# A change to a kernel

A Trainium2 kernel in raw Bass. Each change is traced through the code before it is run; then its result is given, and at the end why.

## The inputs

From the reference program:

~~~python
D_MODEL = 2048
BATCH = 1
SEQ = 256
DEPTH = 2
N_A = DEPTH // 2
N_B = DEPTH - N_A
DA_HEADS = 8
DA_HEAD_DIM = 128
DA_ROT = DA_HEAD_DIM // 4
DA_QKV = 3 * DA_HEADS * 2 * DA_HEAD_DIM
MLA_HEADS = 16
Q_LORA = 384
KV_LORA = 512
QK_NOPE = 128
QK_ROPE = 64
V_DIM = 128
D_FF = 4 * D_MODEL
ROPE_THETA = 500000.0
Q_BLOCK = 128
NORM_EPS = 1e-6
SUBLN_EPS = 1e-5
kernel_name = "yoco_diffattn_mla_hybrid"
_drawn_inputs = setup_inputs
def setup_inputs(seed: int = 0) -> dict:
    key = jax.random.key(seed)
    ks = jax.random.split(key, 24)
    f32 = jnp.float32
    def w(k, shape, fan_in):
        return jax.random.normal(k, shape, f32) * (fan_in ** -0.5)
    def gain(k, shape):
        return 1.0 + 0.02 * jax.random.normal(k, shape, f32)
    return {
        "x": jax.random.normal(ks[0], (BATCH, SEQ, D_MODEL), f32),
        "positions": jnp.broadcast_to(jnp.arange(SEQ, dtype=jnp.int32), (BATCH, SEQ)),
        "a_norm_g": gain(ks[1], (N_A, D_MODEL)),
        "a_w_qkv": w(ks[2], (N_A, D_MODEL, DA_QKV), D_MODEL),
        "a_lambda": 0.1 * jax.random.normal(ks[3], (N_A, 4, DA_HEAD_DIM), f32),
        "a_subln_g": gain(ks[4], (N_A, 2 * DA_HEAD_DIM)),
        "a_w_o": w(ks[5], (N_A, DA_HEADS * 2 * DA_HEAD_DIM, D_MODEL), DA_HEADS * 2 * DA_HEAD_DIM),
        "kv_in_norm_g": gain(ks[6], (D_MODEL,)),
        "w_dkv": w(ks[7], (D_MODEL, KV_LORA + QK_ROPE), D_MODEL),
        "kv_norm_g": gain(ks[8], (KV_LORA,)),
        "w_ukv": w(ks[9], (KV_LORA, MLA_HEADS * (QK_NOPE + V_DIM)), KV_LORA),
        "b_norm_g": gain(ks[10], (N_B, D_MODEL)),
        "b_w_dq": w(ks[11], (N_B, D_MODEL, Q_LORA), D_MODEL),
        "b_q_norm_g": gain(ks[12], (N_B, Q_LORA)),
        "b_w_uq": w(ks[13], (N_B, Q_LORA, MLA_HEADS * (QK_NOPE + QK_ROPE)), Q_LORA),
        "b_w_o": w(ks[14], (N_B, MLA_HEADS * V_DIM, D_MODEL), MLA_HEADS * V_DIM),
        "mlp_norm_g": gain(ks[15], (DEPTH, D_MODEL)),
        "w_up": w(ks[16], (DEPTH, D_MODEL, D_FF), D_MODEL),
        "w_down": w(ks[17], (DEPTH, D_FF, D_MODEL), D_FF),
        "final_norm_g": gain(ks[18], (D_MODEL,)),
    }
def setup_inputs(seed=0):
    import zlib
    import numpy as np
    out = dict(_drawn_inputs(seed))
    spreads = {}
    factors = {'a_subln_g': 4.101,
     'kv_in_norm_g': 8.0,
     'kv_norm_g': 8.0,
     'b_norm_g': 8.0,
     'b_q_norm_g': 8.0,
     'mlp_norm_g': 2.714,
     'final_norm_g': 2.868}
    for name, (base, spread) in spreads.items():
        noise = np.random.default_rng([zlib.crc32(name.encode()), seed]).standard_normal(out[name].shape)
        drawn = base * np.exp(spread * noise) if base else spread * noise
        out[name] = __import__('jax').numpy.asarray(drawn.astype(out[name].dtype))
    for name, factor in factors.items():
        out[name] = (out[name] * factor).astype(out[name].dtype)
    return out
~~~

## The kernel

This version passes the check below. Parts that the changes do not touch are left out, as marked.

~~~python
from contextlib import ExitStack
import concourse.bass as bass
import numpy as np
from concourse import mybir
F32 = mybir.dt.float32
F32R = mybir.dt.float32r
I32 = mybir.dt.int32
ALU = mybir.AluOpType
ACT = mybir.ActivationFunctionType
AX = mybir.AxisListType
P = 128
SEQ, D = 256, 2048
TT = SEQ // P
KC = D // P
NB = 512
DFF = 4 * D
DA_HEADS, DA_DIM, DA_ROT = 8, 128, 32
# ... lines 18 to 24 left out
KEYS = P + 2 * P
DA_PAIRS = DA_HEADS // 2
# ... lines 27 to 31 left out
B_QKV = 0
B_WO = B_QKV + 3 * DA_PAIRS
# ... lines 34 to 36 left out
B_MLA = B_RQ + 1
# ... lines 38 to 71 left out
def trunk(nc, x, positions, a_w_qkv, a_lambda, a_w_o, w_dkv, w_ukv, b_w_dq, b_w_uq, b_w_o, w_up, w_down,
# ... lines 73 to 81 left out
    with ExitStack() as ctx:
# ... lines 83 to 90 left out
        opB = sb("opB", [P, KC, 2, SEQ], F32R)
# ... lines 92 to 94 left out
        stage = sb("stage", [P, TT, NB])
# ... lines 96 to 98 left out
        q_first = sb("q_first", [P, 4, P])
# ... lines 100 to 105 left out
        prob = sb("prob", [P, 4, KEYS])
        attn = sb("attn", [P, 2, KEYS])
        attnT = sb("attnT", [P, 2, KEYS])
        attnT_hl = sb("attnT_hl", [P, 2, 2, KEYS], F32R)
        o_sb = sb("o_sb", [P, 2, TT, 2 * DA_DIM])
        up_sq = o_sb[:].rearrange("p a t n -> p (a t n)").rearrange("p (t n) -> p t n", t=TT)
        v_mla = o_sb[:].rearrange("p a t n -> p (a t n)").rearrange("p (t n) -> p t n", t=TT)
# ... lines 113 to 141 left out
        ors = sb("ors", [P, 4])
        q_hi, q_lo = (q_parts[:, i, :].rearrange("p (h t) -> p h t", h=4) for i in range(2))
        qr = v_hl[:, 0].rearrange("p t (h n) -> p (t h) n", h=2)
        rope_ab = [junk[:, i, :].rearrange("p (t h w) -> p t h w", t=TT, h=4) for i in range(2)]
        weightsT = [attnT, attn]
        k_hi, k_lo = k_parts[:, 0], k_parts[:, 1]
        kr_hi, kr_lo = attnT_hl[:, 0, 0, 0:SEQ], attnT_hl[:, 1, 0, 0:SEQ]
        latents = prob[:].rearrange("p m k -> p (m k)")[:, 0:TT * (ROPE + Q_LORA)].rearrange("p (t n) -> p t n", t=TT)
        g_low = stage[:].rearrange("p t n -> p (t n)")
        g_high = prob[:].rearrange("p m k -> p (m k)")[:, 0:D // 2]
# ... lines 152 to 157 stand in the diff
        trig = prob[:, 0, :].rearrange("p (s w) -> p s w", s=2)[:, :, 0:TT * 48].rearrange(
            "p s (t f) -> p s t f", t=TT)
        turns = prob[:, 1, :].rearrange("p (s w) -> p s w", s=2)[:, :, 0:TT * 48].rearrange(
            "p s (t f) -> p s t f", t=TT)
        turns_lo = prob[:, 2, :].rearrange("p (s w) -> p s w", s=2)[:, :, 0:TT * 48].rearrange(
            "p s (t f) -> p s t f", t=TT)
        turns_hi = sb("turns_hi", [P, 2, TT, 48], F32R)
        acc = [psum(f"acc{s}", [P, 2, NB]) for s in range(2)]
        sides = psum("side", [P, 4, NB])
        side = [sides[:, i, :] for i in range(4)]
# ... lines 168 to 202 left out
        roped = sem("roped")
        qkT_done = sem("qkT_done")
        qkT_ready = sem("qkT_ready")
        qkT_lo = sem("qkT_lo")
# ... lines 207 to 229 left out
        o_ready = [sem("o_ready0"), sem("o_ready1")]
        oT_done = sem("oT_done")
        opB_hi = sem("opB_hi")
        opB_lo = sem("opB_lo")
# ... lines 234 to 333 left out
        def _(pool):
# ... lines 335 to 348 left out
            def sub_norm(p):
                pool.wait_ge(oms_ready, p + 1)
                nc.gpsimd.tensor_tensor(ors[:], oms[:], neg_half[:], ALU.pow).then_inc(ors_ready, 1)
# ... lines 352 to 362 left out
        def _(pe):
            mm, tr = nc.tensor.matmul, nc.tensor.transpose
# ... lines 365 to 383 left out
            def two_halves(b, hf, s, op, first=False, last=False, uses=0):
                for t in range(TT):
                    for h in range(2):
                        pe.wait_ge(lo_ready, 8 * b + hf + h + 1)
                        for c in range(2):
                            start, end = first and h == 0 and c == 0, last and h == 1 and c == 1
# ... lines 390 to 396 left out
                            done = mm(o, a_lo, whi[:, place, :], start=False, stop=end)
                            if end and t == 0:
# ... lines 399 to 402 left out
            def block_tok(b, s, uses, buf, n=NB, ready=None, aside=None, urgent=False):
                for hf in range(8):
                    if ready:
                        ready(hf)
                    if urgent and hf in (0, 6):
                        two_halves(b, hf, s, chunks_of(buf, 2 * hf, 4), first=hf == 0, last=hf == 6, uses=uses)
                    elif not (urgent and hf in (1, 7)):
                        half_tok(b, hf, s, chunks_of(buf, 2 * hf), n, first=hf == 0, last=hf == 7, uses=uses)
                    if aside and hf in aside:
                        aside[hf]()
            def x_sum_squares():
                pe.wait_ge(x_sums, 5)
                for t in range(TT):
                    done = mm(side[3][:, t:t + 1], sum_sb[:, P * t:P * t + P], ones[:, 0:1], start=True, stop=True)
                done.then_inc(xstat, 1)
            def keep_busy(n):
                for _ in range(n):
                    mm(side[2][:, 0:P], junk[:, 0, 0:P], junk[:, 0, 0:P], start=True, stop=True)
# ... lines 421 to 444 left out
            def transpose_qk(i, b0):
                pe.wait_ge(roped, i + 1)
                for hh in range(4):
                    for t in range(TT):
                        done = tr(side[b0 + hh // 2][:, SEQ * (hh % 2) + P * t:SEQ * (hh % 2) + P * t + P],
                                  stage[:, t, P * hh:P * hh + P], ident[:])
                done.then_inc(qkT_done, 1)
# ... lines 452 to 458 stand in the diff
                    o = side[m][:, P:KEYS]
                    mm(o, q_hi[:, m, :], k_hi[:, m, :], start=True, stop=False)
                    mm(o, q_hi[:, m, :], k_lo[:, m, :], start=False, stop=False)
                    mm(o, q_lo[:, m, :], k_hi[:, m, :], start=False, stop=True).then_inc(scores_done, 1)
            def transpose_attn(heads_before, b0, masks):
                pe.wait_ge(masked, masks)
                for h in range(2):
                    pe.wait_ge(attn_ready, 2 * heads_before + 2 * h + 2)
# ... lines 467 to 476 stand in the diff
                    a_hi, a_lo = attnT_hl[:, 0, h, :], attnT_hl[:, 1, h, :]
                    for t, parts in enumerate((((0, 0),), ((P, 0), (2 * P, 1)))):
                        o = side[h][:, SEQ * t:SEQ * t + SEQ]
                        for k, (q0, kt) in enumerate(parts):
                            keys = slice(q0, q0 + P)
                            mm(o, a_hi[:, keys], v_hl[:, 0, kt, cols], start=k == 0, stop=False)
                            mm(o, a_hi[:, keys], v_hl[:, 1, kt, cols], start=False, stop=False)
                            done = mm(o, a_lo[:, keys], v_hl[:, 0, kt, cols], start=False, stop=k == len(parts) - 1)
                    done.then_inc(pv_done, 1)
            def transpose_o(p):
                for h in range(2):
# ... lines 488 to 494 stand in the diff
                return lambda hf: pe.wait_ge(xT_lo, 4 * (first + hf // 2) + 4)
            def qkv(p, first):
                b = B_QKV + 3 * p
                prev = None if first else p - 1
                if first:
                    first_chunks()
                    for hf in range(FIRST // 2, 6):
                        pe.wait_ge(xT_lo, 2 * hf + 2)
                        half_tok(b, hf, 0, chunks_of(opA, 2 * hf))
                    pe.wait_ge(xT_lo, KC)
                    two_halves(b, 6, 0, chunks_of(opA, 12, 4), last=True)
                else:
# ... lines 507 to 519 stand in the diff
                qkv(p, False)
            last = DA_PAIRS - 1
            block_tok(B_WO, 1, U_WO[1], opB, ready=lambda hf: pe.wait_ge(opB_lo, 2 * hf + 2), aside={
                2: lambda: transpose_attn(2 * last, 2, 4 * last + 4),
                3: lambda: da_values(last, 4 * last + 4),
                4: lambda: transpose_o(last)})
            def out_proj(b0, uses):
                for j in range(1, JB):
                    s = (j + 1) % 2
                    block_tok(b0 + j, s, uses[s] + j // 2, opB)
            out_proj(B_WO, U_WO)
            def last_block(b, s, uses, other_uses):
                for hf in range(4):
                    half_tok(b, hf, s, chunks_of(opB, 2 * hf), first=hf == 0, uses=uses, by_tile=hf == 0)
                def products(o, t, hf, cols, alone, end):
                    pe.wait_ge(lo_ready, 8 * b + hf + 1)
                    for c in range(2):
                        a_hi, a_lo = (opB[:, 2 * hf + c, i, P * t:P * t + P] for i in range(2))
# ... lines 538 to 540 left out
                        done = mm(o, a_lo, w_hi, start=False, stop=end and c == 1)
                    if end:
# ... lines 543 to 550 left out
            def mlp(l, v_in):
# ... lines 552 to 561 left out
                with pe.Fori(0, QUARTERS - 1) as q:
                    with pe.Fori(0, JB // 2) as i:
                        for k in range(2):
                            block_tok(B_MLP[l] + 2 * JB * q + JB + 2 * i + k, 1 - k, u[1 - k] + U_QUARTER * q + U_UP + i, opB,
# ... lines 566 to 568 left out
                for j in range(JB):
# ... lines 570 to 574 left out
                    block_tok(B_MLP[l] + 2 * JB * q + JB + j, s, u[s] + U_QUARTER * q + U_UP + j // 2, opB,
                              ready=hidden_ready(q))
            mlp(0, V_WO)
            def transpose_ckv():
                pe.wait_ge(ckv_ready, TT)
                for k in range(2):
                    for cc in range(2):
                        for t in range(TT):
                            col = P * (2 * k + cc)
                            done = tr(side[k][:, SEQ * cc + P * t:SEQ * cc + P * t + P], stage[:, t, col:col + P], ident[:])
# ... lines 585 to 587 left out
            def transpose_cq():
# ... lines 589 to 593 left out
                pe.wait_ge(roped, 2 * DA_PAIRS + 1)
# ... lines 595 to 613 left out
            def transpose_qr(g):
                pe.wait_ge(roped, 2 * DA_PAIRS + 2 + g)
# ... lines 616 to 621 left out
                done.then_inc(qkT_done, 1)
            def mla_scores(g, pr):
# ... lines 624 to 626 left out
                if g:
                    pe.wait_ge(opB_lo, 4 * DA_PAIRS + 2 * (g - 1) + pr + 1)
# ... lines 629 to 658 left out
            def mla_group(g):
                b, prev = B_MLA + g, g - 1
# ... lines 661 to 692 left out
            def heads_ready(hf):
                pe.wait_ge(opB_lo, 4 * DA_PAIRS + hf + 1)
# ... lines 695 to 707 left out
        def _(act):
# ... lines 709 to 734 left out
            def body(b, asides=None, kind=None, nxt=None, end=11):
                for hf in range(3, end):
                    if hf < 8:
                        split(b, hf, kind)
                    else:
                        split(b + 1, hf - 8, nxt)
                    if asides and hf in asides:
                        asides[hf]()
# ... lines 743 to 751 left out
            def x_hi(v, gain):
                act.wait_ge(x_turns, v - JB + 1)
                c = JB * (v % JB)
                if gain is None:
                    fn(opA[:, c:c + 4, 0, :], x_turned, ACT.Copy).then_inc(xT_hi, 4)
                    return
                for k in range(4):
                    fn(opA[:, c + k, 0, :], x_turned[:, k, :], ACT.Copy,
# ... lines 760 to 769 left out
            def x_first_chunk(c):
                fn(opA[:, c, 0, :], xT[:, c, :] if c else x0, ACT.Copy,
# ... lines 772 to 781 left out
            def first_split(c, done):
# ... lines 783 to 786 left out
                fn(whi[:, c, :], raw[:, c // 4, c % 4, :], ACT.Copy).then_inc(done, 1)
            act.dma_start(raw[:, 0, 0, :], W_QKV[:, 0, 0:NB]).then_inc(chunk_in[0], 16)
            act.wait_ge(const_ready, 1)
            fn(rope_a[:, 0, 0, 0:4], neg_half[:], ACT.Copy)
# ... lines 791 to 800 left out
            def drain_scaled(b, s, dst, scale, n=NB):
                act.wait_ge(bank0_done, b + 1)
                for t in range(TT):
                    if t:
                        used(b)
                    fn(dst(t), acc[s][:, t, 0:n], ACT.Copy, scale=scale(t)).then_inc(drained[s], 1)
            def drain_qkv(b, s, dst, i=None):
                act.wait_ge(rs_ready, 1)
                if i is not None and not (isinstance(i, int) and i == 0):
                    act.wait_ge(qkT_done, i)
                drain_scaled(b, s, lambda t: dst[:, t, :], lambda t: rs[:, 0, t:t + 1])
            def drain_v(b):
                act.wait_ge(bank0_done, b + 1)
                for t in range(TT):
                    if t:
                        used(b)
# ... lines 817 to 826 stand in the diff
                fn(k_hi, both(2), ACT.Copy).then_inc(qkT_ready, 1)
            def exps(maps_before, maps, banks, scale):
                for m in maps:
                    act.wait_ge(bias_ready, maps_before + m + 1)
                    for t, (c0, c1) in enumerate(((0, P), (P, KEYS))):
                        done = fn(prob[:, banks[m], c0:c1], prob[:, banks[m], c0:c1], ACT.Exp, scale=scale,
                                  bias=bias[:, banks[m], t:t + 1], accum_out=rowsum[:, banks[m], t:t + 1])
                    done.then_inc(exp_done, 1)
            def copy_attnT(heads_before, b0, dst):
                for h in range(2):
                    act.wait_ge(attnT_done, heads_before + h + 1)
                    fn(dst[:, h, :], side[b0 + h][:, 0:KEYS], ACT.Copy).then_inc(attnT_ready, 1)
            def o_squares(p):
                for h in range(2):
                    act.wait_ge(pv_done, 2 * p + h + 1)
                    for t in range(TT):
                        done = fn(junk[:, h, SEQ * t:SEQ * t + SEQ], side[h][:, SEQ * t:SEQ * t + SEQ], ACT.Square,
                                  accum_out=oss[:, 2 * h + t:2 * h + t + 1])
                done.then_inc(oss_ready, 1)
# ... lines 846 to 859 stand in the diff
                pv = None if first else p - 1
                def squares_after_x(c, i):
                    x_first(c)
                    x_first_squares(i)
                if first:
                    x_first(4)
# ... lines 866 to 873 left out
                    split(b + 1, 0)
                    x_first_squares(0)
                    split(b + 1, 1)
                else:
                    body(b, end=10)
                    drain_qkv(b, 0, stage, 2 * p)
# ... lines 880 to 900 stand in the diff
                drain_v(b + 2)
                split(b + 3, 2)
                exps(4 * p, (2, 3), (0, 1, 2, 3), DA_SCALE)
            qkv(0, True)
            act.wait_ge(gains_ready, 1)
            with act.Fori(1, DA_PAIRS) as p:
                qkv(p, False)
            last = DA_PAIRS - 1
# ... lines 909 to 915 stand in the diff
                    s = (j + 1) % 2
                    body(b0 + j, {6: lambda: x_hi(v0 + j - 1, gain)})
                    x_squares(v0 + j, s, uses[s] + j // 2 + 1)
            out_proj(B_WO, U_WO, V_WO, G_MLP[0])
            def mlp(l, v_in, v_out, nxt, squares_from):
                u = U_MLP[l]
                def hid_high(q, j):
                    act.wait_ge(sqT_done, JB * (QUARTERS * l + q) + j + 1)
                    fn(opB[:, 4 * j:4 * j + 4, 0, :], sqT, ACT.Copy).then_inc(hid_hi, 1)
                def drain_up(q, j):
                    used(B_MLP[l] + 2 * JB * q + j)
                    fn(up_sq, acc[(j + 1) % 2][:], ACT.Copy).then_inc(drained[(j + 1) % 2], 2)
                def up(q, first=None):
                    for j in range(JB):
                        body(B_MLP[l] + 2 * JB * q + j, {6: lambda: hid_high(q, j - 1)} if j else first)
                        drain_up(q, j)
                up(0, {6: lambda: x_hi(v_in + JB - 1, G_MLP[l])})
                with act.Fori(0, QUARTERS - 1) as q:
                    for j in range(JB):
                        body(B_MLP[l] + 2 * JB * q + JB + j, None if j else {6: lambda: hid_high(q, JB - 1)})
                    up(q + 1)
                q = QUARTERS - 1
                for j in range(JB):
                    s = (j + 1) % 2
                    asides = {} if j else {6: lambda: hid_high(q, JB - 1)}
                    if v_out is not None and j:
                        asides[6] = lambda: x_hi(v_out + j - 1, None)
# ... lines 943 to 945 left out
                    else:
                        body(B_MLP[l] + 2 * JB * q + JB + j, asides, nxt=nxt if j == JB - 1 else None)
# ... lines 948 to 959 left out
            def latent(k, b, s, dst, n, c0):
                act.wait_ge(rs_ready, 3)
                used(b)
                for t in range(TT):
                    fn(dst[:, t, 0:n], acc[s][:, t, 0:n], ACT.Copy, scale=rs[:, 2, t:t + 1]).then_inc(drained[s], 1)
# ... lines 965 to 970 left out
            def ckv_scaled():
                act.wait_ge(lat_rs, 1)
                for t in range(TT):
                    fn(stage[:, t, :], stage[:, t, :], ACT.Copy, scale=lrs[:, 0, t:t + 1]).then_inc(ckv_ready, 1)
            def latent_hi(buf, c0, n, bank, gain, done_at):
                act.wait_ge(latT_done, done_at)
                for c in range(n):
                    b, col = bank(c)
                    fn(buf[:, c0 + c, 0, :], b[:, col:col + SEQ], ACT.Copy,
# ... lines 980 to 986 left out
            fn(kr_hi, side[2][:, 0:SEQ], ACT.Copy).then_inc(krT_ready, 1)
            latent_hi(opA, 0, 3, lambda c: (side[3], SEQ * c) if c < 2 else (side[2], SEQ), G_Q, 3)
            def mla_keys(g):
# ... lines 990 to 993 left out
                fn(k_hi, keys, ACT.Copy).then_inc(k_ready, 1)
                fn(k_first[:], keys[:, :, 0:P], ACT.Copy).then_inc(k_ready, 1)
            def mla_queries(g):
                act.wait_ge(pe_halves, 8 * (B_MLA + g) + 4)
                queries = acc[0][:].rearrange("p b (h t) -> p (b h) t", h=2)
                fn(q_hi, queries[:, :, P:SEQ], ACT.Copy).then_inc(q_ready, 1)
                fn(q_first[:], queries[:, :, 0:P], ACT.Copy).then_inc(q_ready, 1)
            def mla_v(g):
                act.wait_ge(pe_halves, 8 * (B_MLA + g) + 8)
                fn(v_mla, acc[0][:], ACT.Copy).then_inc(drained[0], 2)
            def mla_qr(g):
                act.wait_ge(qkT_done, 2 * DA_PAIRS + g + 1)
                for k in range(2):
                    half = slice(ROPE * k, ROPE * k + ROPE)
                    fn(qr[half, k::2, :], side[2][half, :].rearrange("p (h t) -> p h t", h=2),
                       ACT.Copy).then_inc(qr_hi, 1)
# ... lines 1010 to 1017 left out
            def mla_weightsT(g, pr):
                for k in range(2):
                    act.wait_ge(attnT_done, DA_HEADS + 4 * g + 2 * pr + k + 1)
                    fn(weightsT[pr][:, k, :], side[2 * pr + k][:, 0:KEYS], ACT.Copy).then_inc(attnT_ready, 1)
            def mla_hi(g, pr):
                act.wait_ge(pv_done, DA_HEADS + 2 * g + pr + 1)
                c = 4 * g + 2 * pr
                fn(opB[:, c:c + 2, 0, :], side[3 * pr][:].rearrange("p (h t) -> p h t", h=2),
                   ACT.Copy).then_inc(opB_hi, 1)
            def mla_group(g, nxt):
                b, prev = B_MLA + g, g - 1
# ... lines 1029 to 1063 left out
            act.wait_ge(opB_lo, 4 * DA_PAIRS + MLA_PAIRS)
# ... lines 1065 to 1068 left out
            for t in range(TT):
# ... lines 1070 to 1072 left out
                fn(y, y, ACT.Copy, scale=rs[:, 4, t:t + 1]).then_inc(y2_ready, 1)
# ... lines 1074 to 1080 left out
        def _(dve):
            tt_, ts_, stt = nc.vector.tensor_tensor, nc.vector.tensor_scalar, nc.vector.scalar_tensor_tensor
# ... lines 1083 to 1100 left out
            def body(b, asides=None, kind=None, nxt=None, end=11):
                for hf in range(3, end):
                    if hf < 8:
                        split(b, hf, kind)
                    else:
                        split(b + 1, hf - 8, nxt)
                    if asides and hf in asides:
                        asides[hf]()
            def used(b):
                dve.wait_ge(pe_halves, 8 * b + 8)
            def turn(dest, src, tokens):
                for a in tokens:
                    for c in range(4):
                        rows, cols = (slice(32 * k, 32 * k + 32) for k in (a, c))
                        done = nc.vector.transpose(
                            dest[cols].rearrange("p f (t n) -> p f t n", t=TT)[:, :, :, rows],
                            src[rows].rearrange("p t (f n) -> p f t n", f=4)[:, :, :, cols])
                return done
# ... lines 1119 to 1124 left out
            def x_lo(v, gain):
                dve.wait_ge(x_turns, v - JB + 1)
                c = JB * (v % JB)
                if gain is None:
                    dve.wait_ge(xT_hi, 4 * v + 4)
                    tt_(opA[:, c:c + 4, 1, :], x_turned, opA[:, c:c + 4, 0, :].bitcast(F32),
                        ALU.subtract).then_inc(xT_lo, 4)
                    return
                for k in range(4):
                    dve.wait_ge(xT_hi, 4 * v + k + 1)
                    stt(out=opA[:, c + k, 1, :], in0=x_turned[:, k, :], scalar=gains[:, gain + c + k:gain + c + k + 1],
                        in1=opA[:, c + k, 0, :].bitcast(F32), op0=ALU.mult, op1=ALU.subtract).then_inc(xT_lo, 1)
# ... lines 1137 to 1139 left out
            def stream_stats(t, squared):
# ... lines 1141 to 1143 left out
                ts_(xms2[:, t, :], xms[:, t, :], 1.0 / D, EPS, ALU.mult, ALU.add).then_inc(xstat, 1)
# ... lines 1145 to 1152 left out
            def angles():
                dve.wait_ge(small_in, 48)
                tt_(lam_rows[:, 0:4:2, :], lam_rows[:, 0:4:2, :], lam_rows[:, 1:4:2, :], ALU.mult).then_inc(lam_step, 1)
# ... lines 1156 to 1180 left out
            def start_lambda():
                dve.wait_ge(lam_step, 3)
                tt_(lam_s[:, 4:5], lam_s[:, 3:4], lam_s[:, 2:3], ALU.subtract).then_inc(lam_step, 1)
                dve.wait_ge(lam_step, 4)
                ts_(lam_s[:, 5:6], lam_s[:, 4:5], LAM_INIT, None, ALU.subtract).then_inc(lam_step, 1)
                dve.wait_ge(tables_ready, 4)
            neg_lam = lam_s[:, 5:6]
            def other_gains():
                ts_(gains[:, G_SUB:G_END], gains[:, G_SUB:G_END], 1.0 - LAM_INIT, None, ALU.mult).then_inc(gains_ready, 1)
            def x_first_chunk(c):
                dve.wait_ge(xT_hi, c + 1)
                stt(out=opA[:, c, 1, :], in0=xT[:, c, :] if c else x0, scalar=gains[:, G_A + c:G_A + c + 1],
                    in1=opA[:, c, 0, :].bitcast(F32), op0=ALU.mult, op1=ALU.subtract).then_inc(xT_lo, 1)
# ... lines 1194 to 1196 left out
            def x_first_sum(i):
                quads = [xT[:, 4 * c:4 * c + 4, :].rearrange("p c t -> p (c t)") for c in (1, 2, 3, 0)]
                dve.wait_ge(xsq, 2 * i + 2)
                if i == 1:
                    tt_(sum_sb[:], quads[0], quads[1], ALU.add).then_inc(x_sums, 1)
                else:
                    dve.wait_ge(x_sums, i - 1)
                    tt_(sum_sb[:], sum_sb[:], quads[i], ALU.add).then_inc(x_sums, 1)
            def x_fold_sums():
                for k, n in enumerate((2 * SEQ, SEQ)):
                    dve.wait_ge(x_sums, 3 + k)
                    tt_(sum_sb[:, 0:n], sum_sb[:, 0:n], sum_sb[:, n:2 * n], ALU.add).then_inc(x_sums, 1)
            def first_stats():
                dve.wait_ge(xstat, 1)
                ts_(xms2[:, 0, :], side[3][:, 0:TT], 1.0 / D, EPS, ALU.mult, ALU.add).then_inc(xstat, 1)
            def first_split(c, ready, done):
                dve.wait_ge(ready, c // 2 + 1)
                tt_(wlo[:, c, :], raw[:, c // 4, c % 4, :], whi[:, c, :].bitcast(F32), ALU.subtract).then_inc(done, 1)
# ... lines 1215 to 1221 left out
            def rotate(view, cos, sin, heads, width, i, dest=None):
                h = width // 2
                def b(tab, c0, c1):
                    return tab[:, :, c0:c1].unsqueeze(2).to_broadcast([P, TT, heads, c1 - c0])
# ... lines 1226 to 1229 left out
                tt_(a, view, b(cos, 0, width), ALU.mult).then_inc(rope_parts, 1)
                tt_(c[:, :, :, 0:h], view[:, :, :, h:width], b(sin, 0, h), ALU.mult).then_inc(rope_parts, 1)
                tt_(c[:, :, :, h:width], view[:, :, :, 0:h], b(sin, h, width), ALU.mult).then_inc(rope_parts, 1)
                dve.wait_ge(rope_parts, 3 * i + 3)
                if dest is None:
                    tt_(view, a, c, ALU.add).then_inc(roped, 1)
                else:
                    shape = [P, TT, 2, width]
                    tt_(dest.rearrange("p t (h w) -> p t h w", h=2), a.to_broadcast(shape), c.to_broadcast(shape),
                        ALU.add).then_inc(roped, 1)
            def rope_qk(p, k):
                dve.wait_ge(drained[k], (4 if k == 0 else 2) * p + 2)
                if not (isinstance(p, int) and p == 0 and k == 0):
                    dve.wait_ge(roped, 2 * p + k)
                rotate(stage[:].rearrange("p t (h w) -> p t h w", w=DA_DIM)[:, :, :, 0:DA_ROT], cosA, sinA, 4,
                       DA_ROT, 2 * p + k)
            def softmax_bias(maps_before, m, bank, scale):
                dve.wait_ge(scores_done, maps_before + m + 1)
                tt_(prob[:, m, :], bank[:, 0:KEYS], mask[:], ALU.add).then_inc(masked, 1)
                dve.wait_ge(masked, maps_before + m + 1)
                nc.vector.tensor_reduce(nmax[:, m, 0:1], prob[:, m, 0:P], AX.X, ALU.max)
                nc.vector.tensor_reduce(nmax[:, m, 1:2], prob[:, m, P:KEYS], AX.X, ALU.max).then_inc(maxed, 1)
                dve.wait_ge(maxed, maps_before + m + 1)
# ... lines 1253 to 1261 stand in the diff
            def da_attnT_lo(p):
                for h in range(2):
                    dve.wait_ge(attnT_ready, 2 * p + h + 1)
                    tt_(attnT_hl[:, 1, h, :], side[2 + h][:, 0:KEYS], attnT_hl[:, 0, h, :].bitcast(F32),
                        ALU.subtract).then_inc(attnT_lo, 1)
            def v_lo(p, t):
                dve.wait_ge(v_hi, TT * p + t + 1)
                stt(out=v_hl[:, 1, t, :], in0=acc[0][:, t, :], scalar=rs[:, 0, t:t + 1],
                    in1=v_hl[:, 0, t, :].bitcast(F32), op0=ALU.mult, op1=ALU.subtract).then_inc(drained[0], 1)
            def da_softmax(p, maps):
                for m in maps:
                    softmax_bias(4 * p, m, side[m], DA_SCALE)
            def da_weights(p):
# ... lines 1275 to 1277 left out
                ts_(rneg[:], rinv[:], neg_lam, None, ALU.mult).then_inc(rneg_ready, 1)
                tiles = [(h, t, c0, c1) for h in range(2) for t, (c0, c1) in enumerate(((0, P), (P, KEYS)))]
                for h, t, c0, c1 in tiles:
                    ts_(prob[:, 2 * h, c0:c1], prob[:, 2 * h, c0:c1], rinv[:, 2 * h, t:t + 1], None,
                        ALU.mult).then_inc(half_attn, 1)
                dve.wait_ge(rneg_ready, p + 1)
                for k, (h, t, c0, c1) in enumerate(tiles):
                    dve.wait_ge(half_attn, 4 * p + k + 1)
                    stt(out=attn[:, h, c0:c1], in0=prob[:, 2 * h + 1, c0:c1], scalar=rneg[:, 2 * h + 1, t:t + 1],
                        in1=prob[:, 2 * h, c0:c1], op0=ALU.mult, op1=ALU.add).then_inc(attn_ready, 1)
            def o_means(p):
                dve.wait_ge(oss_ready, p + 1)
                ts_(oms[:], oss[:], 1.0 / (2 * DA_DIM), SUB_EPS, ALU.mult, ALU.add).then_inc(oms_ready, 1)
# ... lines 1291 to 1304 stand in the diff
            def qkv(p, first):
                b = B_QKV + 3 * p
                pv = None if first else p - 1
                def last_sum():
                    x_first_sum(3)
                    x_fold_sums()
# ... lines 1311 to 1319 left out
                    last_sum()
                else:
                    body(b, {4: lambda: da_weights(pv)}, end=10)
                    rope_qk(p, 0)
                    split(b + 1, 2)
                def lambda_and_rope():
# ... lines 1326 to 1344 stand in the diff
                    da_softmax(p, (3,))
                asides.update({6: lambda: k_low(p), 8: lambda: da_softmax(p, (0, 1)), 9: softmax_and_values})
                body(b + 2, asides, end=10)
                v_lo(p, 1)
                split(b + 3, 2)
            qkv(0, True)
            with dve.Fori(1, DA_PAIRS) as p:
                qkv(p, False)
            last = DA_PAIRS - 1
            def mean_and_scale():
# ... lines 1355 to 1361 stand in the diff
                for t in range(TT):
                    tt_(xs[:, t, cols], acc[s][:, t, :], xs[:, t, cols], ALU.add).then_inc(drained[s], 1)
            def out_proj(b0, uses, v0, gain):
                add_product(b0, 1, uses[1], slice(0, NB))
                x_turn(v0, (0,), 1, 2 * (uses[1] + 1))
                for j in range(1, JB):
                    s = (j + 1) % 2
                    body(b0 + j, x_turned_over(v0 + j - 1, gain, 1 - s, 2 * (uses[1 - s] + (j - 1) // 2 + 1)))
                    add_product(b0 + j, s, uses[s] + j // 2, slice(NB * j, NB * j + NB))
                    x_turn(v0 + j, (0,), s, 2 * (uses[s] + j // 2 + 1))
            out_proj(B_WO, U_WO, V_WO, G_MLP[0])
            def g_columns(j):
                return (g_low if j < 2 else g_high)[:, NB * (j % 2):NB * (j % 2) + NB]
            def mlp(l, v_in, v_out, nxt):
                u = U_MLP[l]
                def square_up(q, j):
                    s = (j + 1) % 2
                    dve.wait_ge(drained[s], 2 * (u[s] + U_QUARTER * q + j // 2 + 1))
                    stt(out=up_sq, in0=up_sq, scalar=0.0, in1=up_sq, op0=ALU.max, op1=ALU.mult).then_inc(sq_done, 1)
                def up_turn(q, j, tokens):
                    dve.wait_ge(sq_done, JB * (QUARTERS * l + q) + j + 1)
                    done = turn(sqT, up_sq, tokens)
                    if 3 in tokens:
                        done.then_inc(sqT_done, 1)
                def hid_low(q, j):
# ... lines 1387 to 1389 left out
                    tt_(opB[:, 4 * j:4 * j + 4, 1, :], sqT, opB[:, 4 * j:4 * j + 4, 0, :].bitcast(F32),
                        ALU.subtract).then_inc(hid_lo, 2)
                def turned(q, j):
                    return {3: lambda: up_turn(q, j, (0, 1)), 4: lambda: up_turn(q, j, (2, 3)), 5: lambda: hid_low(q, j)}
                def up(q, first=None):
                    for j in range(JB):
                        body(B_MLP[l] + 2 * JB * q + j, turned(q, j - 1) if j else first)
                        square_up(q, j)
                def with_norm_weight(j):
                    dve.wait_ge(g_out_in, 32)
                    for t in range(TT):
                        dve.wait_ge(xsq, 2 * (V_MLP1 + j) + t + 1)
                        y = xs[:, t, NB * j:NB * j + NB]
                        tt_(y, y, g_columns(j), ALU.mult).then_inc(xg_ready, 1)
                def add_scaled(b, s, prior, cols):
# ... lines 1405 to 1407 left out
                    for t in range(TT):
                        stt(out=xs[:, t, cols], in0=acc[s][:, t, :], scalar=rs[:, 2 * l + 1, t:t + 1],
                            in1=xs[:, t, cols], op0=ALU.mult, op1=ALU.add).then_inc(drained[s], 1)
                up(0, {**x_turned_over(v_in + JB - 1, G_MLP[l], 0, 2 * u[0]), 7: lambda: stream_stats(2 * l + 1, True)})
                with dve.Fori(0, QUARTERS - 1) as q:
                    for j in range(JB):
                        b, s = B_MLP[l] + 2 * JB * q + JB + j, (j + 1) % 2
                        body(b, None if j else turned(q, JB - 1))
# ... lines 1416 to 1418 left out
                for j in range(JB):
                    b, s = B_MLP[l] + 2 * JB * q + JB + j, (j + 1) % 2
                    asides = {} if j else turned(q, JB - 1)
                    if v_out is not None and j:
                        asides = x_turned_over(v_out + j - 1, None, 1 - s,
# ... lines 1424 to 1437 left out
            def latent_stats(k, width):
                dve.wait_ge(lat_ss, 2 * k + 2)
                ts_(lms[:, k, :], lss[:, k, :], 1.0 / width, EPS, ALU.mult, ALU.add).then_inc(lat_ms, 1)
            def latent_lo(buf, c0, n, bank, before, gain):
                for c in range(n):
                    dve.wait_ge(latT_hi, before + min(n, 2 * (c // 2) + 2))
                    b, col = bank(c)
                    stt(out=buf[:, c0 + c, 1, :], in0=b[:, col:col + SEQ], scalar=gains[:, gain + c:gain + c + 1],
                        in1=buf[:, c0 + c, 0, :].bitcast(F32), op0=ALU.mult, op1=ALU.subtract).then_inc(latT_lo, 1)
# ... lines 1447 to 1452 left out
            dve.wait_ge(roped, 2 * DA_PAIRS)
# ... lines 1454 to 1457 left out
            tt_(kr_lo, side[2][:, 0:SEQ], kr_hi.bitcast(F32), ALU.subtract).then_inc(krT_ready, 1)
            def score_scales():
                dve.wait_ge(lat_rs, 2)
                for k, scale in enumerate((MLA_SCALE, -MLA_SCALE)):
                    ts_(q_scale[:, k, :], lrs[:, 1, :], scale, None, ALU.mult).then_inc(q_scaled, 1)
                dve.wait_ge(q_scaled, 2)
            def mla_rope(g):
                dve.wait_ge(pe_halves, 8 * (B_MLA + g) + 6)
                dve.wait_ge(roped, 2 * DA_PAIRS + 1 + g)
# ... lines 1467 to 1471 left out
                tt_(a, view, b(cosB, 0, ROPE), ALU.mult).then_inc(rope_sums, 1)
                tt_(c[:, :, :, 0:h], view[:, :, :, h:ROPE], b(sinB, 0, h), ALU.mult).then_inc(rope_sums, 1)
                tt_(c[:, :, :, h:ROPE], view[:, :, :, 0:h], b(sinB, h, ROPE), ALU.mult).then_inc(drained[1], 2)
                dve.wait_ge(rope_sums, 2 * g + 2)
                dve.wait_ge(drained[1], 2 * (U_MLA[1] + 2 * g + 1) + 2)
                tt_(stage[:, :, 0:4 * ROPE].rearrange("p t (h w) -> p t h w", h=4), a, c, ALU.add).then_inc(roped, 1)
            def mla_softmax(g, pr):
                maps = 4 * DA_PAIRS + 4 * g
                for m in (2 * pr, 2 * pr + 1):
                    dve.wait_ge(scores_done, maps + m + 1)
                    tt_(prob[:, m, :], side[m][:, 0:KEYS], mask[:], ALU.add).then_inc(masked, 1)
                    dve.wait_ge(masked, maps + m + 1)
                    nc.vector.tensor_reduce(nmax[:, m, 0:1], prob[:, m, 0:P], AX.X, ALU.max)
                    nc.vector.tensor_reduce(nmax[:, m, 1:2], prob[:, m, P:KEYS], AX.X, ALU.max).then_inc(maxed, 1)
                    dve.wait_ge(maxed, maps + m + 1)
                    tt_(bias[:, m, :], nmax[:, m, :], q_scale[:, 1, :], ALU.mult).then_inc(bias_ready, 1)
            def mla_weights(g, pr):
                for m in (2 * pr, 2 * pr + 1):
# ... lines 1490 to 1492 left out
                    for t, (c0, c1) in enumerate(((0, P), (P, KEYS))):
                        ts_(prob[:, m, c0:c1], prob[:, m, c0:c1], rinv[:, m, t:t + 1], None,
                            ALU.mult).then_inc(attn_ready, 1)
            def mla_k_lo(g):
                dve.wait_ge(k_ready, 2 * g + 2)
                tt_(k_lo, acc[1][:].rearrange("p b (h t) -> p (b h) t", h=2), k_hi.bitcast(F32),
                    ALU.subtract).then_inc(drained[1], 2)
            def mla_q_lo(g):
                dve.wait_ge(q_ready, 2 * g + 2)
                tt_(q_lo, acc[0][:].rearrange("p b (h t) -> p (b h) t", h=2)[:, :, P:SEQ], q_hi.bitcast(F32),
                    ALU.subtract).then_inc(drained[0], 2)
# ... lines 1504 to 1510 left out
            def mla_lo(g, pr):
                dve.wait_ge(opB_hi, 4 * DA_PAIRS + 2 * g + pr + 1)
                c = 4 * g + 2 * pr
                tt_(opB[:, c:c + 2, 1, :], side[3 * pr][:].rearrange("p (h t) -> p h t", h=2),
                    opB[:, c:c + 2, 0, :].bitcast(F32), ALU.subtract).then_inc(opB_lo, 1)
            def mla_group(g, nxt):
                b, prev = B_MLA + g, g - 1
# ... lines 1518 to 1556 left out
            ts_(xms_most[:], xms[:, 4, :], 1.0 / D, EPS, ALU.mult, ALU.add).then_inc(xstat, 1)
# ... lines 1558 to 1562 left out
            def with_gain(t, part, k):
                columns = slice(D - NB + part.start, D - NB + part.stop)
                dve.wait_ge(x_last, k)
                tt_(y_last[:, t, part], xs[:, t, columns], g_columns(JB - 1)[:, part], ALU.mult).then_inc(xg_ready, 1)
            def scaled(t, squares, most, k):
                dve.wait_ge(xsq, 2 * (V_MLP1 + JB - 1) + k)
                dve.wait_ge(xstat, 9 + k)
                ts_(xms2[:, 4, t:t + 1], squares, 1.0 / D, most, ALU.mult, ALU.add).then_inc(xstat, 1)
                dve.wait_ge(rs_ready, 5 + t)
                dve.wait_ge(xg_ready, 2 * (JB - 1) + k)
                for y in (xs[:, t, 0:NB], xs[:, t, NB:2 * NB], y_last[:, t, :]):
                    ts_(y, y, rs[:, 4, t:t + 1], None, ALU.mult).then_inc(out_ready[t], 1)
# ... lines 1575 to 1584 left out
            ts_(xms_part[:], xss_part[:, 0:1], 1.0 / D, xms_most[:, 1:2], ALU.mult, ALU.add).then_inc(xstat, 1)
# ... lines 1586 to 1605 left out
~~~

## The check

Each version is built for the chip and then run in the instruction-level simulator with its race detector on. The run must end, and the outputs must be finite and agree with the reference within bounds. A version can fail by a data race, a semaphore race, a deadlock, NaN or inf, wrong values, a read of memory that it has not written, or a refusal by the build. The simulator fills memory that was never written with NaN and refuses most reads of bytes that still belong to an earlier tile. The race detector takes semaphore waits and drains, with what follows from them, as order. Queue order serves between TensorE's matmuls and transposes, except in the row-tile case below; on another engine it does not order a compute instruction's write after an earlier compute instruction's read, whatever the distance. It also counts as data races, when nothing orders them, two engines on one PSUM bank and 32-partition quadrant, reads included; two matmuls from different row tiles of one tiling mode into one bank and quadrant; and two Pool instructions in which different Q7 cores both read or both write the same 16 partitions, the cores being counted from each operand's start partition. A wait on an engine's compute instruction covers its earlier compute instructions. Most reads of SBUF or PSUM bytes last written under another tensor's name are refused, padding included.

## Change 1, to the kernel above

~~~diff
--- before.py
+++ after.py
@@ -152,6 +152,8 @@
         y_last = o_sb[:].rearrange("p h t (a n) -> p (h t a) n", a=1).rearrange("p (t k) n -> p t (k n)", t=TT)
         last_cols = (slice(0, SEQ), slice(SEQ, NB))
         sum_sb = junk[:].rearrange("p a n -> p (a n)")
+        o_da = o_sb[:].rearrange("p a t n -> p (a t n)").rearrange("p (t h n) -> p t h n", t=TT, h=2)
+        da_turned = prob[:].rearrange("p m k -> p (m k)")[:, 0:4 * SEQ].rearrange("p (f t) -> p f t", f=4)
         x_turned = o_sb[:].rearrange("p a t n -> p (a t) n")
         sqT = junk[:].rearrange("p h (f t) -> p (h f) t", f=2)
         lam_rows = o_sb[:, 0].rearrange("p t (a n) -> p (t a) n", a=2)
@@ -452,7 +454,8 @@
             def da_scores(p, first=False):
                 pe.wait_ge(qkT_lo, 2 * p + 2)
                 if not first:
-                    pe.wait_ge(opB_lo, 4 * p)
+                    for h in range(2):
+                        pe.wait_ge(o_ready[h], p)
                 for m in range(4):
                     mm(side[m][:, 0:P], q_first[:, m, :], k_first[:, m, :], start=True, stop=True)
                 for m in range(4):
@@ -467,10 +470,8 @@
                     for k in range(3):
                         done = tr(side[b0 + h][:, P * k:P * k + P], attn[:, h, P * k:P * k + P], ident[:])
                     done.then_inc(attnT_done, 1)
-            def da_values(p, v_drained, lows=None):
+            def da_values(p, v_drained):
                 pe.wait_ge(drained[0], v_drained)
-                if lows is not None:
-                    pe.wait_ge(qkT_lo, lows)
                 for h in range(2):
                     pe.wait_ge(attnT_lo, 2 * p + h + 1)
                     cols = slice(2 * DA_DIM * h, 2 * DA_DIM * (h + 1))
@@ -488,7 +489,7 @@
                     pe.wait_ge(o_ready[h], p + 1)
                     for e in range(2):
                         for t in range(TT):
-                            done = tr(side[h][:, SEQ * e + P * t:SEQ * e + P * t + P], o_sb[:, h, t, P * e:P * e + P],
+                            done = tr(side[h][:, SEQ * e + P * t:SEQ * e + P * t + P], o_da[:, t, h, P * e:P * e + P],
                                       ident[:])
                     done.then_inc(oT_done, 1)
             def opA_ready(first):
@@ -507,13 +508,10 @@
                     block_tok(b, 0, 2 * p, opA, urgent=True)
                 block_tok(b + 1, 1, p, opA, urgent=True, aside={2: x_sum_squares} if first else {
                     1: lambda: transpose_attn(2 * prev, 2, 4 * prev + 4),
-                    2: lambda: transpose_qk(2 * p, 0),
-                    4: lambda: da_values(prev, 4 * prev + 4, 2 * prev + 3)})
+                    4: lambda: da_values(prev, 4 * prev + 4)})
                 aside = {3: lambda: transpose_qk(2 * p + 1, 2), 5: lambda: da_scores(p, first)}
                 if first:
                     aside[1] = lambda: transpose_qk(2 * p, 0)
-                else:
-                    aside[1] = lambda: transpose_o(prev)
                 block_tok(b + 2, 0, 2 * p + 1, opA, urgent=True, aside=aside)
             qkv(0, True)
             with pe.Fori(1, DA_PAIRS) as p:
@@ -817,10 +815,10 @@
                     fn(v_hl[:, 0, t, :], acc[0][:, t, :], ACT.Copy, scale=rs[:, 0, t:t + 1]).then_inc(v_hi, 1)
             def both(b0, n=2):
                 return sides[:, b0:b0 + n, :].rearrange("p b (h t) -> p (b h) t", h=2)
-            def copy_q(p):
+            def copy_q(p, turned):
                 act.wait_ge(qkT_done, 2 * p + 1)
-                fn(q_first[:], both(0)[:, :, 0:P], ACT.Copy)
-                fn(q_hi, both(0)[:, :, P:SEQ], ACT.Copy).then_inc(qkT_ready, 1)
+                fn(q_first[:], turned[:, :, 0:P], ACT.Copy)
+                fn(q_hi, turned[:, :, P:SEQ], ACT.Copy).then_inc(qkT_ready, 1)
             def copy_k(p):
                 act.wait_ge(qkT_done, 2 * p + 2)
                 fn(k_first[:], both(2)[:, :, 0:P], ACT.Copy)
@@ -846,14 +844,14 @@
             def o_scale(p):
                 act.wait_ge(ors_ready, p + 1)
                 for t in range(TT):
-                    done = fn(o_sb[:, 1, t, :], side[1][:, SEQ * t:SEQ * t + SEQ], ACT.Copy,
+                    done = fn(o_da[:, t, 1, :], side[1][:, SEQ * t:SEQ * t + SEQ], ACT.Copy,
                               scale=ors[:, 2 + t:3 + t])
                 done.then_inc(o_ready[1], 1)
-            def o_hi(p):
+            def o_hi(p, turned):
                 for h in range(2):
                     act.wait_ge(oT_done, 2 * p + h + 1)
                     for e in range(2):
-                        fn(opB[:, bass.ds(4 * p + 2 * h + e, 1), 0, :], side[h][:, SEQ * e:SEQ * e + SEQ].unsqueeze(1),
+                        fn(opB[:, bass.ds(4 * p + 2 * h + e, 1), 0, :], turned[:, 2 * h + e:2 * h + e + 1, :],
                            ACT.Copy, scale=gains[:, G_SUB + e:G_SUB + e + 1]).then_inc(opB_hi, 1)
             def qkv(p, first):
                 b = B_QKV + 3 * p
@@ -880,21 +878,23 @@
                 split(b + 1, 2)
                 def first_drain():
                     drain_qkv(b, 0, stage, 2 * p)
+                def o_scale_copy_q():
+                    o_scale(pv)
+                    copy_q(p, da_turned)
                 def copy_q_drain_k():
-                    copy_q(p)
+                    copy_q(p, both(0))
                     drain_qkv(b + 1, 1, stage, 2 * p + 1)
                 body(b + 1, {5: first_drain, 8: start_tables} if first else {
                     4: lambda: copy_attnT(2 * pv, 2, attnT_hl[:, 0]),
-                    5: lambda: copy_q(p),
                     7: lambda: o_squares(pv),
-                    8: lambda: o_scale(pv)}, end=10)
+                    8: o_scale_copy_q}, end=10)
                 if first:
                     split(b + 2, 2)
                     asides = {3: copy_q_drain_k}
                 else:
                     drain_qkv(b + 1, 1, stage, 2 * p + 1)
                     split(b + 2, 2)
-                    asides = {4: lambda: o_hi(pv)}
+                    asides = {5: lambda: o_hi(pv, da_turned)}
                 asides.update({6: lambda: copy_k(p),
                                9: lambda: exps(4 * p, (0, 1), (0, 1, 2, 3), DA_SCALE)})
                 body(b + 2, asides, end=10)
@@ -909,7 +909,7 @@
             def squares_and_scale():
                 o_squares(last)
                 o_scale(last)
-            body(B_WO, {4: lambda: copy_attnT(2 * last, 2, attnT_hl[:, 0]), 6: squares_and_scale, 7: lambda: o_hi(last)})
+            body(B_WO, {4: lambda: copy_attnT(2 * last, 2, attnT_hl[:, 0]), 6: squares_and_scale, 7: lambda: o_hi(last, both(0))})
             def out_proj(b0, uses, v0, gain):
                 x_squares(v0, 1, uses[1] + 1)
                 for j in range(1, JB):
@@ -1253,9 +1253,21 @@
                 ts_(bias[:, m, :], nmax[:, m, :], -scale, None, ALU.mult).then_inc(bias_ready, 1)
             def both(b0, n=2):
                 return sides[:, b0:b0 + n, :].rearrange("p b (h t) -> p (b h) t", h=2)
-            def q_low(p):
+            def q_turn(p, tokens):
+                dve.wait_ge(roped, 2 * p + 1)
+                done = turn(da_turned, stage, tokens)
+                if 3 in tokens:
+                    done.then_inc(qkT_done, 1)
+            def o_turn(p, tokens):
+                for h in range(2):
+                    dve.wait_ge(o_ready[h], p + 1)
+                dve.wait_ge(qkT_lo, 2 * p + 3)
+                done = turn(da_turned, o_da.rearrange("p t h n -> p t (h n)"), tokens)
+                if 3 in tokens:
+                    done.then_inc(oT_done, 2)
+            def q_low(p, turned):
                 dve.wait_ge(qkT_ready, 2 * p + 1)
-                tt_(q_lo, both(0)[:, :, P:SEQ], q_hi.bitcast(F32), ALU.subtract).then_inc(qkT_lo, 1)
+                tt_(q_lo, turned[:, :, P:SEQ], q_hi.bitcast(F32), ALU.subtract).then_inc(qkT_lo, 1)
             def k_low(p):
                 dve.wait_ge(qkT_ready, 2 * p + 2)
                 tt_(k_lo, both(2), k_hi.bitcast(F32), ALU.subtract).then_inc(qkT_lo, 1)
@@ -1291,14 +1303,14 @@
             def o_scale(p):
                 dve.wait_ge(ors_ready, p + 1)
                 for t in range(TT):
-                    done = ts_(o_sb[:, 0, t, :], side[0][:, SEQ * t:SEQ * t + SEQ], ors[:, t:t + 1], None, ALU.mult)
+                    done = ts_(o_da[:, t, 0, :], side[0][:, SEQ * t:SEQ * t + SEQ], ors[:, t:t + 1], None, ALU.mult)
                 done.then_inc(o_ready[0], 1)
-            def o_lo(p):
+            def o_lo(p, turned):
                 for h in range(2):
                     dve.wait_ge(opB_hi, 4 * p + 2 * h + 2)
                     for e in range(2):
                         stt(out=opB[:, bass.ds(4 * p + 2 * h + e, 1), 1, :],
-                            in0=side[h][:, SEQ * e:SEQ * e + SEQ].unsqueeze(1),
+                            in0=turned[:, 2 * h + e:2 * h + e + 1, :],
                             scalar=gains[:, G_SUB + e:G_SUB + e + 1],
                             in1=opB[:, bass.ds(4 * p + 2 * h + e, 1), 0, :].bitcast(F32), op0=ALU.mult,
                             op1=ALU.subtract).then_inc(opB_lo, 1)
@@ -1326,19 +1338,30 @@
                     start_lambda()
                     rope_qk(p, 0)
                 def q_low_rope_k():
-                    q_low(p)
+                    q_low(p, both(0))
                     rope_qk(p, 1)
+                def weights_lo_and_turn():
+                    da_attnT_lo(pv)
+                    q_turn(p, (1,))
+                def o_low():
+                    o_lo(pv, da_turned)
+                    dve.wait_ge(opB_lo, 4 * pv + 4)
+                def q_low_and_turn_o():
+                    q_low(p, da_turned)
+                    o_turn(pv, (0, 1))
                 body(b + 1, {3: angles, 4: first_stats, 5: whole_turns, 7: last_angles, 8: other_gains,
                              9: lambda_and_rope} if first else {
-                    4: lambda: da_attnT_lo(pv), 5: lambda: q_low(p),
-                    7: lambda: o_means(pv), 8: lambda: o_scale(pv)}, end=10)
+                    3: lambda: q_turn(p, (0,)), 4: weights_lo_and_turn, 5: lambda: q_turn(p, (2,)),
+                    6: lambda: q_turn(p, (3,)), 7: lambda: o_means(pv), 8: lambda: o_scale(pv),
+                    9: q_low_and_turn_o}, end=10)
                 if first:
                     split(b + 2, 2)
                     asides = {3: q_low_rope_k}
                 else:
                     rope_qk(p, 1)
                     split(b + 2, 2)
-                    asides = {4: lambda: o_lo(pv)}
+                    asides = {3: lambda: o_turn(pv, (2,)), 4: lambda: o_turn(pv, (3,)),
+                              7: o_low}
                 def softmax_and_values():
                     da_softmax(p, (2,))
                     v_lo(p, 0)
@@ -1355,7 +1378,7 @@
                 o_means(last)
                 o_scale(last)
             body(B_WO, {3: lambda: da_weights(last), 4: lambda: da_attnT_lo(last), 6: mean_and_scale,
-                        7: lambda: o_lo(last)})
+                        7: lambda: o_lo(last, both(0))})
             dve.wait_ge(x_in, 16 * JB)
             def add_product(b, s, uses, cols):
                 used(b)
~~~

### Trace

1. Hunks in order.
- Views: `o_da` is `o_sb` flat as (t h n), [P,2,2,256]. `da_turned` is the first 1024 of the 1536 floats of `prob`, [P,4,256]: maps 0 and 1 and columns 0–255 of map 2.
- PE `da_scores`: the wait on `opB_lo` 4p becomes `o_ready[h]` ≥ p.
- PE `da_values`: the `qkT_lo` wait goes. `transpose_o` reads `o_da`.
- PE loop: `transpose_qk(2p,0)` and `transpose_o(prev)` go for p ≥ 1.
- ACT: `copy_q` and `o_hi` take a source; `o_scale` writes `o_da`; `copy_q` moves to step 8, `o_hi` to step 5 of b+2.
- DVE: `q_turn` increments `qkT_done` by 1, `o_turn` increments `oT_done` by 2; `q_low`, `o_lo` take a source; asides are rearranged; `o_low` adds a wait on `opB_lo`.

2. Shapes. `turn(da_turned, stage, tokens)`: the source slice is [32,2,512], viewed with f=4 as [32,4,2,128] and cut to [32,4,2,32]. The destination slice [32,4,256] is split to [32,4,2,128] and cut by `rows` to [32,4,2,32]. Element (row 32a+i, tile t, column 128f+32c+j) lands at partition 32c+j, head f, column 128t+32a+i. That is the order `both(0)` gave for `q`. Tokens 0, 1, 2 and 3 are each turned once, so every byte is written. For `o`, column 256h+128e gives f=2h+e, and `turned[:, 2h+e:2h+e+1, :]` is [P,1,256] against opB's `bass.ds(4p+2h+e,1)`, the same shape. With `both(0)`, bank h half e is also index 2h+e. VectorE transposes 32×32 blocks, and each instruction has one SBUF input, so the two-input quadrant hang does not arise.

3. Does `q_turn` overwrite `prob` while `da_weights(pv)` still reads it? On DVE the queue does not order a write after a read. `da_weights(pv)` runs at step 4 of body(b); then `rope_qk(p,0)` ends in `tt_(view, a, c, ALU.add).then_inc(roped, 1)`. `q_turn` opens with `dve.wait_ge(roped, 2 * p + 1)`. At p=1 that is 3, incremented after the weights on the same engine, so the wait covers them. ACT's `exps` writes precede `da_weights`, whose first wait lies in omitted lines 1275 to 1277 that the diff does not alter. At p=3 the value is 7, the same relation.

4. Is `qkT_done`, now fed by two engines, ambiguous? Pair 0: PE adds 1, 2. For p=1, DVE makes 3, PE `transpose_qk(3,2)` makes 4. PE's addition waits for `roped` 4, from `rope_qk(1,1)`, issued after `q_turn` (3,) on DVE, so 3 comes first. DVE's 3 follows `roped` 3, which needs the drain that waited `qkT_done` 2. At p=3 the values are 7, then 8, so MLA's waits from 2·DA_PAIRS+1 keep their meaning. ACT's drain into `stage` waits 2p+1, hence after all four turns have read it.

5. `copy_q` formerly waited on a PE increment that followed `da_scores(p-1)`. What now keeps ACT's write to `q_first` and `q_hi` after those matmul reads? `copy_attnT(2 * pv, ...)` at step 4 waits `attnT_done`, incremented by PE after `da_scores(pv)`; `copy_q` follows at step 8. For `q_lo`, DVE waited `scores_done` through map 3 of the previous pair.

6. The old `copy_q` at step 5 also stood between `rope_qk(p,0)` and ACT's `o_squares` write to `junk`. Is that ordering lost? `o_squares` waits `pv_done`; PE's `da_values` waits `attnT_lo`; DVE increments that in `weights_lo_and_turn`, after `rope_qk(p,0)`. The chain replaces the old one. `rope_qk(p,1)` comes after `o_means` waited `oss_ready`.

7. PSUM banks. `da_values(prev)` writes side 0 and 1 without the removed `qkT_lo` wait. For p ≥ 1 `q` no longer stands there. Their last readers are the softmax adds, closed by `transpose_attn`'s `masked` ≥ 4·prev+4. For pair 0, `q` was read before its scores. Next, `da_scores(p)` rewrites side 0 and 1 after `o_ready[0]` and `o_ready[1]` ≥ p: DVE's scale of side 0, and ACT's of side 1, which is behind its squares of both banks. Side 2 and 3 are refilled by `transpose_qk(2p+1,2)` after PE's own `attnT_lo` wait, and by the scores after `qkT_lo` 2p+2, which is `k_low`.

8. Reuse of `da_turned` by `o_turn(pv)`. Its `dve.wait_ge(qkT_lo, 2 * p + 3)` with pv=0 is 3; `q_low(1)` makes exactly 3. It covers DVE's read, and `q_low` waited `qkT_ready` 3, whose increment stands on ACT's second copy and so covers `q_first`'s too. `o_da` is complete since both `o_ready` reach pv+1.

9. `oT_done` goes 2, 4, 6 by DVE, then 7, 8 by PE. ACT's waits for pv=0 are 1 and 2, for pv=2 are 5 and 6, and for the last 7 and 8. All are reachable, and PE's final additions follow `o_ready` 4.

10. After that, softmax rewrites `prob` at step 8 of b+2. `o_low` at step 7 waits `opB_hi` up to 4pv+4 (ACT's reads), then `dve.wait_ge(opB_lo, 4 * pv + 4)` (its own reads). At pv=2 this is 12, and three pairs give 12. Both kinds of reader are therefore finished.

11. `o_da` is rewritten by both `o_scale` copies in the next pair, after `ors_ready`; that follows Pool's wait on `oms_ready`, which DVE increments after `o_turn`. For the last pair PE reads `o_da` and ACT waits `oT_done`.

12. Can the new order deadlock? In b+1: PE transposes attention at 1; ACT and DVE finish it at 4; PE runs values at 4; ACT squares, DVE means at 7; Pool; both scale at 8; ACT copies `q`; DVE's 9 takes `q_low` and `o_turn`. Then ACT drains `k`, DVE ropes, PE transposes `k` at 3 of b+2. DVE finishes `o` at 4, ACT's `o_hi` is 5, `copy_k` 6, DVE `k_low` 6, `o_low` 7. PE's scores at 5 need `k_low` and `o_ready` only, so they no longer depend on `o_low`, and DVE reaches step 8 without a cycle.

13. Weighing: no fault remains. The riskiest new access is softmax's write of `prob` over the turned `o`, closed by `dve.wait_ge(opB_lo, 4 * pv + 4)` with the `opB_hi` wait before it. Residual doubt lies in omitted lines. The forecast is a pass.

Verdict before the run: it passes the check (chance of passing: 87 in 100).

### Result

The version passed the check. It also gave the right result on a Trainium2 chip.

## Why change 1 passed

A near version failed with a data race:

~~~text
RaceCondition: Single-core race (core 0)
WRITE(prob) without proper synchronization with prior op READ(prob) which is DVE instruction #157, but this WRITE is only synchronized with DVE instructions through #155.
Prior Instruction I-9433 : DVE TensorTensor wait:S[qkT_ready]>=R[DVE_tmp_9367] out=[dt.float32r@q_parts_set+512:[[1024, 128], [1, 512]]] in=[dt.float32@prob_set+128:[[1536, 128], [256, 4], [1, 128]], dt.float32@q_parts_set:[[1024, 128], [1, 512]]] op=AluOpType.subtract  update:S[qkT_lo]++1
[cut]
~~~

From that version to this one:

~~~diff
--- before.py
+++ after.py
@@ -1262,4 +1262,5 @@
                 for h in range(2):
                     dve.wait_ge(o_ready[h], p + 1)
+                dve.wait_ge(qkT_lo, 2 * p + 3)
                 done = turn(da_turned, o_da.rearrange("p t h n -> p t (h n)"), tokens)
                 if 3 in tokens:
@@ -1343,4 +1344,7 @@
                     da_attnT_lo(pv)
                     q_turn(p, (1,))
+                def o_low():
+                    o_lo(pv, da_turned)
+                    dve.wait_ge(opB_lo, 4 * pv + 4)
                 def q_low_and_turn_o():
                     q_low(p, da_turned)
@@ -1358,5 +1362,5 @@
                     split(b + 2, 2)
                     asides = {3: lambda: o_turn(pv, (2,)), 4: lambda: o_turn(pv, (3,)),
-                              7: lambda: o_lo(pv, da_turned)}
+                              7: o_low}
                 def softmax_and_values():
                     da_softmax(p, (2,))
~~~

The riskiest spot is `da_turned`, a view of `prob` that holds `q` first and `o` straight after, with DVE both reading the first and writing the second. `q_low(p, da_turned)` reads `turned[:, :, P:SEQ]`, and `o_turn` then transposes over the same bytes. The check states the rule: outside TensorE, queue order does not order a compute instruction's write after an earlier compute instruction's read.

In this version `dve.wait_ge(qkT_lo, 2 * p + 3)` in `o_turn` closes it. With pv=0 it waits for 3, the increment that `q_low` makes for pair 1. `q_low` itself waited on `qkT_ready`, so ACT's `copy_q` reads are covered too.

The near version lacked that wait. Its message names the read: a DVE subtract waiting on `qkT_ready`, updating `qkT_lo`, with input `prob_set+128` in steps of 256, which is `q_low`. The writer is cut off, but the printed code leaves `o_turn`: its `o_ready` waits cover only DVE work before `q_low`, which fits #155 against the read at #157, while softmax's later write waits on `scores_done`, which PE raises only after its own wait on `qkT_lo`, and so is already behind `q_low`.

The near version also lacked `dve.wait_ge(opB_lo, 4 * pv + 4)` in `o_low`. By the same rule that wait keeps softmax's later write of `prob` behind `o_lo`'s reads; no run of a version lacking only this wait is shown.

The trace in hindsight. Step 8 decided it: it found the `qkT_lo` wait, with 3 for pv=0, and saw that it covers both DVE's and ACT's reads. Step 10 closed the second reuse, at 12 for pv=2. Step 13 ranked softmax's write riskiest, while the near run's message shows the read closed in step 8. Step 3 left the first wait of `da_weights` to omitted lines, and step 13 kept doubt about omitted lines; the pass settles both for the simulator, and the separate chip run gave the right result.

To carry over. When a change reuses one SBUF view for a second value, check that a wait or an explicit drain covers the last DVE read of the first before the DVE write of the second, since queue position does not count for that in this check.
